# A change to a kernel

A Trainium2 kernel in raw Bass. Each change is traced through the code before it is run; then its result is given, and at the end why.

## The inputs

From the reference program:

~~~python
D_MODEL = 1024
BATCH = 1
SEQ = 1024
DEPTH = 2
DEC_BATCH = 8
DEC_SEQ = 16
PAST_LEN = 512
CHUNK = 64
N_ATTN_LAYERS = (DEPTH + 1) // 2
N_SSM_LAYERS = DEPTH // 2
EPS = 1e-6
F32 = jnp.float32
A_HEADS = 8
A_KV_HEADS = 2
A_GROUP = A_HEADS // A_KV_HEADS
HEAD_DIM = 64
A_WIDTH = A_HEADS * HEAD_DIM
KV_WIDTH = A_KV_HEADS * HEAD_DIM
WINDOW = 128
BAND_CHUNKS = WINDOW // CHUNK
ROPE_DIM = HEAD_DIM // 4
ROPE_THETA = 500000.0
ATTN_SCALE = HEAD_DIM ** -0.5
WIN_CACHE = min(WINDOW, PAST_LEN)
WIN_PROMPT = min(WINDOW, SEQ)
B_WIDTH = D_MODEL // 2
B_CONV = 3
AB_IN = A_WIDTH + 2 * KV_WIDTH + 3 * B_WIDTH
AB_OUT_IN = A_WIDTH + B_WIDTH
SSM_INNER = 2 * D_MODEL
SSM_HEADDIM = 64
SSM_HEADS = SSM_INNER // SSM_HEADDIM
SSM_GROUPS = 4
SSM_HPG = SSM_HEADS // SSM_GROUPS
SSM_STATE = 128
SSM_CONV = 4
SSM_GN = SSM_GROUPS * SSM_STATE
SSM_CONV_CH = SSM_INNER + 2 * SSM_GN
SSM_IN = 2 * SSM_INNER + 2 * SSM_GN + SSM_HEADS
D_FF = -(-8 * D_MODEL // (3 * 256)) * 256
def setup_inputs(seed: int = 0) -> dict:
    key = jax.random.key(seed)
    ks = jax.random.split(key, 26)
    NA, NS = N_ATTN_LAYERS, N_SSM_LAYERS
    def nrm(k, shape, scale):
        return jax.random.normal(k, shape, F32) * scale
    dt0 = jnp.exp(jax.random.uniform(ks[20], (NS, SSM_HEADS), F32, math.log(1e-3), math.log(1e-1)))
    return {
        'x_prompt': nrm(ks[0], (BATCH, SEQ, D_MODEL), 1.0),
        'x_sample': nrm(ks[1], (DEC_BATCH, DEC_SEQ, D_MODEL), 1.0),
        'cache_attn_k': nrm(ks[2], (NA, DEC_BATCH, WIN_CACHE, A_KV_HEADS, HEAD_DIM), 1.0),
        'cache_attn_v': nrm(ks[3], (NA, DEC_BATCH, WIN_CACHE, A_KV_HEADS, HEAD_DIM), 1.0),
        'state_sconv': nrm(ks[4], (NA, DEC_BATCH, B_CONV - 1, B_WIDTH), 1.0),
        'state_ssm_conv': nrm(ks[5], (NS, DEC_BATCH, SSM_CONV - 1, SSM_CONV_CH), 1.0),
        'state_ssm': nrm(ks[6], (NS, DEC_BATCH, SSM_HEADS, SSM_HEADDIM, SSM_STATE), 0.1),
        'norm_g': 1.0 + nrm(ks[7], (DEPTH, 4, D_MODEL), 0.05),
        'ab_w_in': nrm(ks[8], (NA, D_MODEL, AB_IN), D_MODEL ** -0.5),
        'ab_w_out': nrm(ks[9], (NA, AB_OUT_IN, D_MODEL), AB_OUT_IN ** -0.5),
        'attn_sinks': nrm(ks[10], (NA, A_HEADS), 0.5),
        'sconv_w': nrm(ks[11], (NA, B_CONV, B_WIDTH), B_CONV ** -0.5),
        'ssm_w_in': nrm(ks[12], (NS, D_MODEL, SSM_IN), D_MODEL ** -0.5),
        'ssm_conv_w': nrm(ks[13], (NS, SSM_CONV, SSM_CONV_CH), SSM_CONV ** -0.5),
        'ssm_conv_b': nrm(ks[14], (NS, SSM_CONV_CH), 0.02),
        'ssm_dt_bias': dt0 + jnp.log(-jnp.expm1(-dt0)),
        'ssm_a_log': jnp.log(jax.random.uniform(ks[15], (NS, SSM_HEADS), F32, 1.0, 16.0)),
        'ssm_d': 1.0 + nrm(ks[16], (NS, SSM_HEADS), 0.1),
        'ssm_norm_g': 1.0 + nrm(ks[17], (NS, SSM_INNER), 0.05),
        'ssm_w_out': nrm(ks[18], (NS, SSM_INNER, D_MODEL), SSM_INNER ** -0.5),
        'ffn_w_gate': nrm(ks[19], (DEPTH, D_MODEL, D_FF), D_MODEL ** -0.5),
        'ffn_w_up': nrm(ks[21], (DEPTH, D_MODEL, D_FF), D_MODEL ** -0.5),
        'ffn_w_down': nrm(ks[22], (DEPTH, D_FF, D_MODEL), D_FF ** -0.5),
    }
def setup_inputs(seed=0):
    import zlib
    import numpy as np
    out = dict(_drawn_inputs(seed))
    spreads = {}
    factors = {'attn_sinks': 8.0}
    for name, (base, spread) in spreads.items():
        noise = np.random.default_rng([zlib.crc32(name.encode()), seed]).standard_normal(out[name].shape)
        drawn = base * np.exp(spread * noise) if base else spread * noise
        out[name] = __import__('jax').numpy.asarray(drawn.astype(out[name].dtype))
    for name, factor in factors.items():
        out[name] = (out[name] * factor).astype(out[name].dtype)
    return out
~~~

## The kernel

This version passes the check below. Parts that the changes do not touch are left out, as marked.

~~~python
from contextlib import ExitStack
import numpy as np
import concourse.bass as bass
from concourse import mybir
F32, F16 = mybir.dt.float32, mybir.dt.float16
AF = mybir.ActivationFunctionType
ALU = mybir.AluOpType
AX_X = mybir.AxisListType.X
ds = bass.ds
P = 128
D, SEQ, STREAMS, STEP = 1024, 1024, 8, 16
T = SEQ + STREAMS * STEP
TT = T // P
BLOCKS, BW = 3, T // 3
BT = TT // BLOCKS
KD = D // P
HEADS, GROUP, HD, CHUNK = 8, 4, 64, 64
# ... lines 18 to 22 left out
SG, SHPG, SHD, SN = 4, 8, 64, 128
SHEADS = SG * SHPG
GW = SHPG * SHD
UNIT = KD * P
WSCALE = 64.0
EPS = 1e-6
# ... lines 29 to 33 left out
class Core:
    def __init__(self, nc, ctx, segments):
        self.nc, self.ctx = nc, ctx
# ... lines 37 to 39 left out
        for w, _ in segments:
# ... lines 41 to 49 left out
    def sbuf(self, name, shape, dtype, ctx=None):
        return (ctx or self.ctx).enter_context(self.nc.sbuf_tensor(name, shape, dtype))
    def psum(self, name, shape, ctx):
        return ctx.enter_context(self.nc.psum_tensor(name, shape, F32))
    def sem(self, name):
        self.stage_sems.append(self.nc.alloc_semaphore(name))
        return self.stage_sems[-1]
    def end_stage(self):
        self.nc.clear_and_free_semaphores(self.stage_sems)
        self.nc.all_engine_barrier()
        self.stage_sems = []
# ... lines 61 to 63 left out
    def load_weights(self, sp, u, i=0):
        if u >= self.starts[-1]:
            return
        (w, cols), start = self.segment_of(u)
        if u >= 2:
            sp.wait_ge(self.w_hi_ready, u - 1 + 2 * i)
            sp.wait_ge(self.w_lo_ready, u - 1 + 2 * i)
        src = w[ds(u - start + 2 * i, 1), :, :].rearrange("a p c -> (a p) c") if not isinstance(i, int) \
            else w[u - start + 2 * i, :, :]
        sp.dma_start(self.w_raw[:, u % 2, 0:cols], src).then_inc(self.w_loaded[u % 2], 16)
    def split_hi(self, act, u, i=0, acc=None, acc_value=None):
        if u >= self.starts[-1]:
            return
        cols = self.segment_of(u)[0][1]
        act.wait_ge(self.w_loaded[u % 2], 16 * (u // 2 + 1) + 16 * i)
        if acc is not None:
            act.wait_ge(acc, acc_value)
        self.nc.scalar.activation(self.w_hi[:, u % 2, 0:cols], self.w_raw[:, u % 2, 0:cols], AF.Copy,
                                  scale=WSCALE).then_inc(self.w_hi_ready, 1)
    def split_lo(self, dve, u, i=0, acc=None, acc_value=None):
        if u >= self.starts[-1]:
            return
        cols = self.segment_of(u)[0][1]
        if acc is not None:
            dve.wait_ge(acc, acc_value)
        dve.wait_ge(self.w_hi_ready, u + 1 + 2 * i)
        self.nc.vector.scalar_tensor_tensor(self.w_lo[:, u % 2, 0:cols], self.w_raw[:, u % 2, 0:cols], WSCALE,
                                            self.w_hi[:, u % 2, 0:cols], ALU.mult, ALU.subtract
                                            ).then_inc(self.w_lo_ready, 1)
# ... lines 93 to 95 left out
    def multiply(self, out, u, k_tiles, x_hi, x_lo, k0, cols, first, last, tile_ready=None):
        for k in range(k_tiles):
            if tile_ready is not None:
                tile_ready(k)
            wh = self.w_hi[:, u % 2, k * P:(k + 1) * P]
            wl = self.w_lo[:, u % 2, k * P:(k + 1) * P]
            xh, xl = x_hi[:, k0 + k, cols], x_lo[:, k0 + k, cols]
            self.nc.tensor.matmul(out, wh, xh, start=(first and k == 0), stop=False)
            self.nc.tensor.matmul(out, wh, xl, start=False, stop=False)
            mm = self.nc.tensor.matmul(out, wl, xh, start=False, stop=(last and k == k_tiles - 1))
        return mm
def blk(b):
    return slice(b * BW, (b + 1) * BW)
# ... lines 109 to 118 left out
def load_ring(c, sp, s, e):
    own = max(0, e - s - 4) // 2
    if own > 0:
        with sp.Fori(0, own) as i:
            c.load_weights(sp, s + 4, i)
            c.load_weights(sp, s + 5, i)
    for u in range(s + 4 + 2 * own, e + 4):
        c.load_weights(sp, u)
def split_u(c, eng, split, s, u, i, last, acc, per=BLOCKS):
    if last:
        n = u + 2 + 2 * i
        split(eng, n, 0, acc, per * (u + 2 * i - s + 1))
# ... lines 131 to 181 stand in the diff
                self.x_done(sp, KD)
            sp.dma_start(self.xr[:, b % 2], self.x_in[:, :, blk(b)]).then_inc(self.x_loaded[b], 16)
        half = KD // 2
        for b in range(BLOCKS):
            for k in range(2):
                self.x_done(sp, KD * b + half * (k + 1))
                sp.dma_start(self.x_out[:, k * half:(k + 1) * half, blk(b)],
                             self.c.y[:, k * half:(k + 1) * half, blk(b)]).then_inc(self.x_stored, 16)
    def x_done(self, sp, tiles):
        if self.pre:
            sp.wait_ge(self.x_ready, tiles)
        else:
            sp.wait_ge(self.x_ready, tiles // 2)
            sp.wait_ge(self.x_pool, tiles // 2)
    def sync_end(self, sp):
        if self.post:
# ... lines 198 to 221 stand in the diff
    def tile_ready(self, pe, b):
        def wait(k):
            if k < self.pool_lo:
                pe.wait_ge(self.lo_pool, self.pool_lo * b + k + 1)
# ... lines 226 to 233 stand in the diff
            root(b)
            if b + 1 < BLOCKS:
                begin(b + 1, range(3, 4))
# ... lines 237 to 258 stand in the diff
                if b:
                    if j < self.pool_lo:
                        dve.wait_ge(self.lo_pool, self.pool_lo * (b - 1) + j + 1)
# ... lines 262 to 281 stand in the diff
                if self.post:
                    act.wait_ge(self.x_ready, KD * b + j + 1)
                else:
                    act.wait_ge(self.x_loaded[b], 16)
                n = (KD - 1) * b + j - 1
                if j and n >= 4:
                    act.wait_ge(self.sum_done, n - 3)
# ... lines 289 to 303 stand in the diff
            for j in tiles:
                if j:
                    n = (KD - 1) * b + j - 1
# ... lines 307 to 309 left out
                    g.tensor_tensor(c.acc[:, blk(b)], c.acc[:, blk(b)], self.sq[:, n % 4], ALU.add
                                    ).then_inc(self.sum_done, 1)
        def finish(b):
# ... lines 313 to 316 left out
        if self.pre:
            self.in_turn(add, lambda b: None, finish)
            return
        for b in range(BLOCKS):
            for j in range(1, KD, 2):
                pool.wait_ge(self.x_loaded[b], 16)
                pool.wait_ge(self.scaled, KD * b + j + 1)
                y = c.y[:, j, blk(b)]
                g.tensor_tensor(y, y, self.xr[:, b % 2, j], ALU.add).then_inc(self.x_pool, 1)
# ... lines 326 to 352 stand in the diff
        tables = c.sbuf("rope_tables", [P, 2, T], F32, ctx)
        raw = c.sbuf("qkv_raw", [P, 3, BW], F32, ctx)
# ... lines 355 to 363 stand in the diff
        block = ctx.enter_context(nc.Block())
        def q_parts(j, b):
            lo, hi = b * BW // CHUNK, min((b + 1) * BW, SEQ) // CHUNK
            parts = [(c.q_prompt[:, lo:hi, j, :], 0, (hi - lo) * CHUNK)]
            if b == BLOCKS - 1:
                parts.append((c.q_stream[:, :, j, :], (hi - lo) * CHUNK, BW))
# ... lines 370 to 376 stand in the diff
            sp.wait_ge(v_ready, 3)
            sp.dma_start(a["kv_prompt"][0], c.k[:, SEQ - P:SEQ]).then_inc(kv_stored, 16)
            sp.dma_start(a["kv_prompt"][1], c.v[:, SEQ - P:SEQ]).then_inc(kv_stored, 16)
            sp.dma_start(a["kv_sample"][0], c.k[:, SEQ:T]).then_inc(kv_stored, 16)
            sp.dma_start(a["kv_sample"][1], c.v[:, SEQ:T]).then_inc(kv_stored, 16)
            sp.wait_ge(kv_stored, 64)
        @block.tensor
        def _(pe):
            def swap(m):
                pe.wait_ge(raw_ready, m + 1)
                if m >= 3:
# ... lines 388 to 397 stand in the diff
            swap(1)
            for j in range(1, n):
                c.weights_split(pe, s + j)
                for b in range(BLOCKS):
                    m = 3 * j + b
                    pe.wait_ge(raw_ready, m - 2)
                    c.multiply(bank[b][:, 0:BW], s + j, KD, c.x_hi, c.x_lo, 0, blk(b), True, True
                               ).then_inc(acc_ready, 1)
                    if m <= 3 * rot:
# ... lines 407 to 413 stand in the diff
                    act.wait_ge(acc_ready, m + 1)
                    if j < rot:
                        if m >= 3:
                            act.wait_ge(swap_ready, m - 2)
                            act.wait_ge(cos_done, m - 2)
                        nc.scalar.mul(raw[:, b, :], bank[b][:, 0:BW], 1 / WSCALE).then_inc(raw_ready, 1)
                    else:
                        nc.scalar.mul(c.v[:, blk(b)], bank[b][:, 0:BW], 1 / WSCALE).then_inc(v_ready, 1)
# ... lines 422 to 428 stand in the diff
                    m = 3 * j + b
                    parts = q_parts(j, b) if j < rot - 1 else [(c.k[:, blk(b)], 0, BW)]
# ... lines 431 to 433 left out
                    nc.vector.tensor_tensor(part[:, 0, m % 2, :], raw[:, b, :], tables[:, 0, blk(b)],
                                            ALU.mult).then_inc(cos_done, 1)
                    dve.wait_ge(swap_ready, m + 1)
                    nc.vector.tensor_tensor(part[:, 1, m % 2, :], swapped[b][:, 0:BW], tables[:, 1, blk(b)],
                                            ALU.mult).then_inc(sin_done, 1)
# ... lines 439 to 448 left out
        def _(pool):
            lead.gpsimd(pool)
# ... lines 451 to 459 left out
def stage_mixer(c, a, s):
    nc = c.nc
    scale = HD ** -0.5
# ... lines 463 to 465 left out
    with ExitStack() as ctx:
# ... lines 467 to 480 left out
        den_ready, inv_ready, prob_ready, pt_ready, pta_copied, ptb_copied = (
# ... lines 482 to 490 left out
        bank = [c.psum(f"cv{b}", [P, 512], ctx) for b in range(2)]
        hist_loaded, zeroed, taps_loaded = c.sem("shist_loaded"), c.sem("shist_zeroed"), c.sem("staps_loaded")
        acc_ready, gate_ready, u_ready, tap_done, gated_ready, gated_hi, gated_lo = (
            c.sem("cv_" + x) for x in ("acc", "gate", "u", "tap", "gated", "hi", "lo"))
        hist_stored = c.sem("shist_stored")
        block = ctx.enter_context(nc.Block())
# ... lines 497 to 531 left out
        def _(pe):
            def front(i):
# ... lines 534 to 540 left out
                for g in range(2):
                    half = slice(64 * g, 64 * g + 64)
                    for w in range(units):
# ... lines 544 to 546 left out
                        if step[0] == "stream":
                            pe.matmul(o[0:rows, 0:P], lhs, cache[half, 0, step[1], :], start=True, stop=True)
                            mm = pe.matmul(o[0:rows, P:P + nb], lhs, c.k[half, t0:t0 + nb], start=True, stop=True)
                        else:
                            mm = pe.matmul(o[0:rows, w * 192:w * 192 + na + nb], lhs, c.k[half, k0:k0 + na + nb],
# ... lines 552 to 555 left out
                if step[0] == "stream":
                    mm = pe.transpose(ps_v[0:nb, P:2 * P], c.v[:, t0:t0 + nb], c.ident)
                else:
                    mm = pe.transpose(ps_v[0:na, 0:P], c.v[:, k0:k0 + na], c.ident)
                    if nb:
                        mm = pe.transpose(ps_v[0:nb, P:2 * P], c.v[:, k0 + na:k0 + na + nb], c.ident)
                mm.then_inc(v_ready, 1)
            def transposes(i):
# ... lines 564 to 569 left out
                for n in range(2 * units):
                    mm = pe.transpose(ps_p[0][0:na, n * rows:(n + 1) * rows], prob[0:rows, i % 2, n, 0:na],
                                      c.ident[0:rows, 0:rows])
                    if nb:
                        mm = pe.transpose(ps_p[1][0:nb, n * rows:(n + 1) * rows], prob[0:rows, i % 2, n, na:na + nb],
                                          c.ident[0:rows, 0:rows])
                mm.then_inc(pt_ready, 1)
            def times_values(i):
# ... lines 578 to 584 left out
                for g in range(2):
                    half = slice(64 * g, 64 * g + 64)
                    for w in range(units):
# ... lines 588 to 590 left out
                        mm = pe.matmul(o, va, prob_t[0:na, i % 2, 0, n * rows:(n + 1) * rows], start=True, stop=not nb)
# ... lines 592 to 595 left out
            def project(ms):
                for m in ms:
                    c.weights_split(pe, s + m // BLOCKS)
                    if m >= 2:
                        j, kind, b = products[m - 2]
                        if kind == 1:
                            pe.wait_ge(u_ready, 4 * j + (b + 1 if b < BLOCKS - 1 else 4))
                        else:
                            pe.wait_ge((gate_ready, None, gated_ready)[kind], BLOCKS * j + b + 1)
                    c.multiply(bank[m % 2][:, 0:BW], s + m // BLOCKS, KD, c.x_hi, c.x_lo, 0, blk(m % BLOCKS),
                               True, True).then_inc(acc_ready, 1)
# ... lines 607 to 804 left out
def stage_project_y(c, tag, s, per, k_tiles, x_hi, x_lo):
    nc = c.nc
    steps = KD * per // 2
    tiles = 2 // per
    with ExitStack() as ctx:
        sq = c.sbuf(tag + "_sq", [P, 3, BW], F32, ctx)
        bank = [c.psum(f"{tag}{b}", [P, 512], ctx) for b in range(3)]
        acc_ready, y_ready, sq_ready, sum_done = (c.sem(f"{tag}_{x}") for x in ("acc", "y", "sq", "sum"))
        block = ctx.enter_context(nc.Block())
        @block.sync
        def _(sp):
            load_ring(c, sp, s, s + KD * per)
        @block.tensor
        def _(pe):
            def body(i, first, last):
                for j in range(2):
                    begins = per == 1 or j == 0
                    c.weights_split(pe, s + j, i)
                    for b in range(BLOCKS):
# ... lines 824 to 826 left out
                        c.multiply(bank[b][:, 0:BW], s + j, k_tiles, x_hi, x_lo,
                                   0 if per == 1 else j * k_tiles, blk(b), begins, per == 1 or j == 1
                                   ).then_inc(acc_ready, 1)
            run(pe, steps, body)
        @block.scalar
        def _(act):
            def body(i, first, last):
                for j in range(2):
                    if per == 1 or j == 1:
                        t = j if per == 1 else 0
                        for b in range(BLOCKS):
                            m = 3 * t + b
                            act.wait_ge(acc_ready, 3 * j + b + 1 + 6 * i)
                            nc.scalar.mul(c.y[:, ds(tiles * i + t, 1), blk(b)], bank[b][:, 0:BW].unsqueeze(1),
                                          1 / WSCALE).then_inc(y_ready, 1)
                            if not (first and m < 3):
                                act.wait_ge(sum_done, m - 2 + 3 * tiles * i)
# ... lines 844 to 848 left out
        def _(dve):
            def body(i, first, last):
                for j in range(2):
                    if per == 1 or j == 1:
                        t = j if per == 1 else 0
                        for b in range(BLOCKS):
                            m = 3 * t + b
                            dve.wait_ge(sq_ready, m + 1 + 3 * tiles * i)
                            if first and t == 0:
                                nc.vector.tensor_copy(c.acc[:, blk(b)], sq[:, b, :]).then_inc(sum_done, 1)
                            else:
                                dve.wait_ge(sum_done, m - 2 + 3 * tiles * i)
                                nc.vector.tensor_tensor(c.acc[:, blk(b)], c.acc[:, blk(b)], sq[:, b, :], ALU.add
                                                        ).then_inc(sum_done, 1)
                    split_u(c, dve, c.split_lo, s, s + j, i, last, acc_ready)
# ... lines 864 to 872 stand in the diff
            lead.sync(sp)
            lead.sync_end(sp)
        @block.tensor
        def _(pe):
            lead.tensor(pe)
        @block.scalar
        def _(act):
            lead.scalar(act)
        @block.vector
        def _(dve):
            lead.vector(dve)
        @block.gpsimd
        def _(pool):
            lead.gpsimd(pool)
def stage_gate_up(c, tag, s, mid_hi, mid_lo, post, pre, x_in, x_out):
    nc = c.nc
    with ExitStack() as ctx:
        sil = c.sbuf(tag + "_silu", [P, 3, BW], F32, ctx)
        mid = c.sbuf(tag + "_mid", [P, 3, BW], F32, ctx)
        bank = [c.psum(f"{tag}{b}", [P, 512], ctx) for b in range(6)]
        late_hi, late_lo = (x[:, FT - 18:FT, :].rearrange("p j t -> p (j t)").bitcast(F32) for x in (mid_hi, mid_lo))
# ... lines 894 to 900 stand in the diff
        def acc_at(first, j, b):
            return 2 * b + j + 1 if first else 3 * j + b + 1
        def split_next(eng, split, j, i, first, last):
            if first:
                split(eng, s + j + 2, 0, acc_ready, 5 + j)
            else:
                split_u(c, eng, split, s, s + j, i, last, acc_ready)
        @block.sync
        def _(sp):
            lead.sync(sp)
            load_ring(c, sp, s, s + 2 * FT)
# ... lines 912 to 921 stand in the diff
                    return
                for j, used in enumerate((sil_ready, mid_ready)):
                    c.weights_split(pe, s + j, i)
                    for b in range(BLOCKS):
                        pe.wait_ge(used, b - 2 + 3 * i)
                        c.multiply(bank[3 * j + b][:, 0:BW], s + j, KD, c.x_hi, c.x_lo, 0, blk(b), True, True
                                   ).then_inc(acc_ready, 1)
            run(pe, FT, body)
        @block.scalar
        def _(act):
            lead.scalar(act)
            def body(i, first, last):
                for b in range(BLOCKS):
                    act.wait_ge(acc_ready, acc_at(first, 0, b) + 6 * i)
# ... lines 936 to 946 left out
        def _(dve):
            lead.vector(dve)
            def body(i, first, last):
                split_next(dve, c.split_lo, 0, i, first, last)
                for b in range(BLOCKS):
                    dve.wait_ge(acc_ready, acc_at(first, 1, b) + 6 * i)
# ... lines 953 to 955 left out
                    nc.vector.scalar_tensor_tensor(mid[:, b, :], bank[3 + b][:, 0:BW], 1 / WSCALE, sil[:, b, :],
                                                   ALU.mult, ALU.mult).then_inc(mid_ready, 1)
# ... lines 958 to 960 left out
        def _(pool):
            lead.gpsimd(pool)
            with pool.Fori(0, FT) as i:
                for b in range(BLOCKS):
                    pool.wait_ge(hi_ready, b + 1 + 3 * i)
                    nc.gpsimd.tensor_tensor(mid_lo[:, ds(i, 1), blk(b)], mid[:, b, :].unsqueeze(1),
                                            mid_hi[:, ds(i, 1), blk(b)], ALU.subtract).then_inc(lo_ready, 1)
# ... lines 968 to 975 left out
class SSM:
    def __init__(self, c, ctx):
        shape = [P, TT, SHEADS]
        self.dt, self.ea, self.dend = (c.sbuf("ssm_" + n, shape, F32, ctx) for n in ("dt", "ea", "dend"))
        self.chunk_decay = c.sbuf("ssm_chunk_decay", [P, SEQ // P, SHEADS], F32, ctx)
        self.stream_decay = c.sbuf("ssm_stream_decay", [P, STREAMS, SHEADS], F32, ctx)
        self.d = c.sbuf("ssm_d", [P, SHEADS], F32, ctx)
        self.da_hi, self.da_lo = (c.sbuf("ssm_" + n, shape, F16, ctx) for n in ("da_hi", "da_lo"))
        self.tri_strict = c.sbuf("ssm_tri_strict", [P, P], F16, ctx)
def stage_dt(c, a, s, m, x_in, x_out):
    nc, n = c.nc, TT * SHEADS
    np_ = SEQ // P * SHEADS
    with ExitStack() as ctx:
        rows = c.sbuf("ssm_rows", [P, 3, SHEADS], F32, ctx)
        neg_a = c.sbuf("ssm_neg_a", [P, SHEADS], F32, ctx)
        work = c.sbuf("ssm_work", [P, 6, n], F32, ctx)
        dta = c.sbuf("ssm_dta", [P, TT, SHEADS], F32, ctx)
        by_s = c.sbuf("ssm_by_stream", [P, STREAMS, SHEADS], F32, ctx)
        ps_dt, ps_cum, ps_tot, ps_str = (c.psum("dt_" + x, [P, 512], ctx) for x in ("raw", "cum", "tot", "str"))
        rows_loaded, acc_ready, sums_ready = c.sem("ssm_rows_loaded"), c.sem("dt_acc"), c.sem("dt_sums")
        neg_abs, exp_done, u_ready, ln_done, da_ready, a_ready = (
# ... lines 997 to 1003 stand in the diff
            return t[:, :, :].rearrange("p a b -> p (a b)")
        def w(k):
            return work[:, k, :]
        @block.sync
        def _(sp):
            sp.dma_start(rows[:, :, :], a["ssm_rows"]).then_inc(rows_loaded, 16)
            lead.sync(sp)
            load_ring(c, sp, s, s + 1)
            lead.sync_end(sp)
        @block.tensor
        def _(pe):
# ... lines 1015 to 1022 stand in the diff
                        ready(k)
                        xh, xl = (x[:, k, t * P:(t + 1) * P] for x in (c.x_hi, c.x_lo))
                        pe.matmul(out, xh, wh[:, k, :], start=(k == 0), stop=False)
                        pe.matmul(out, xl, wh[:, k, :], start=False, stop=False)
                        mm = pe.matmul(out, xh, wl[:, k, :], start=False, stop=(k == KD - 1))
                    if t == TT - 1:
                        mm.then_inc(acc_ready, 1)
# ... lines 1030 to 1039 left out
        def _(dve):
# ... lines 1041 to 1043 left out
            dve.wait_ge(acc_ready, 1)
            bias = rows[:, 0, :].unsqueeze(1).to_broadcast([P, TT, SHEADS])
            v.scalar_tensor_tensor(w(0).rearrange("p (a b) -> p a b", a=TT),
                                   ps_dt[:, 0:n].rearrange("p (a b) -> p a b", a=TT), 1 / WSCALE, bias,
                                   ALU.mult, ALU.add).then_inc(step, 1)
            dve.wait_ge(step, 1)
            v.tensor_scalar(w(1), w(0), -1.0, None, ALU.mult).then_inc(step, 1)
# ... lines 1051 to 1054 left out
            v.tensor_scalar(w(3), w(2), 1.0, None, ALU.add).then_inc(u_ready, 1)
            dve.wait_ge(u_ready, 1)
            v.tensor_scalar(w(4), w(3), -1.0, None, ALU.add).then_inc(step, 1)
# ... lines 1058 to 1104 left out
        def _(pool):
            lead.gpsimd(pool)
def stage_ssm(c, a, s, m):
# ... lines 1108 to 1110 left out
    with ExitStack() as ctx:
# ... lines 1112 to 1117 left out
        gains = sb("gains", [P, SG * 4])
# ... lines 1119 to 1126 left out
        sq = flat[:, 0:3 * BW].rearrange("p (b n) -> p b n", b=3)
        SLOTS = 4
        state = sb("state", [P, SLOTS, GW])
        ssq, root, inv = sb("ssq", [P, TT]), sb("root", [P, TT]), sb("inv", [P, TT])
# ... lines 1131 to 1135 left out
        sem = lambda name: c.sem("ss_" + name)
# ... lines 1137 to 1147 left out
        root_ready, inv_ready, yn_ready, t_ready, ghi_ready, glo_ready = (
            sem(x) for x in ("root_ready", "inv_ready", "yn", "t", "ghi", "glo"))
# ... lines 1150 to 1153 left out
        block = ctx.enter_context(nc.Block())
        def chunk(t):
            return slice(t * P, (t + 1) * P)
        def wait_ge(engine, semaphore, value):
            if not isinstance(value, int) or value > 0:
                engine.wait_ge(semaphore, value)
        def each_group(engine, body, end=None):
# ... lines 1161 to 1170 left out
        END = n_units
# ... lines 1172 to 1239 left out
            def project(g, j, blocks=range(BLOCKS)):
                for b in blocks:
                    wait_ge(pe, pad_ready, 4 * (j - 1) + (b + 1 if b < 2 else 4) + 4 * n_conv * g)
                    c.multiply(conv_bank[b][:, 0:BW], s + j, KD, c.x_hi, c.x_lo, 0, blk(b), True, True
                               ).then_inc(conv_acc, 1)
# ... lines 1245 to 1508 left out
        def _(dve):
# ... lines 1510 to 1653 left out
            def end():
# ... lines 1655 to 1745 left out
def build(nc, a):
    c_ctx = ExitStack()
    with c_ctx as ctx:
# ... lines 1749 to 1752 left out
        c.x_hi, c.x_lo = c.sbuf("x_hi", [P, KD, T], F16), c.sbuf("x_lo", [P, KD, T], F16)
        c.y = c.sbuf("y", [P, KD, T], F32)
        c.acc = c.sbuf("acc", [P, T], F32)
        c.eps = c.sbuf("eps", [P, 1], F32)
        c.consts = c.sbuf("consts", [P, len(MATRICES) * P + STREAMS], F32)
        c.gains = c.sbuf("gains", [P, 2 * 4 * KD], F32)
        (c.ident, c.ones, c.swap, c.tri_incl, c.tri_strict, c.tri_block, c.block_ones) = (
            c.consts[:, n * P:(n + 1) * P] for n in range(len(MATRICES)))
# ... lines 1761 to 1768 stand in the diff
                q = c.y[:, 0:4, :].rearrange("p j t -> p (j t)")
                c.q_prompt = q[:, 0:4 * SEQ].rearrange("p (n j q) -> p n j q", j=4, q=CHUNK)
                c.q_stream = q[:, 4 * SEQ:4 * T].rearrange("p (n j q) -> p n j q", j=4, q=STEP)
                c.k, c.v = c.y[:, 4, :], c.y[:, 5, :]
                stage_qkv(c, a, 0)
                c.end_stage()
# ... lines 1775 to 1806 left out
def _rope():
    half = ROPE // 2
    inv = np.power(np.float32(500000.0), -np.arange(half, dtype=np.float32) / np.float32(half)).astype(np.float32)
# ... lines 1810 to 1822 left out
def _group_order(w):
    x, b, c = np.split(w, [SG * GW, SG * GW + SG * SN], axis=-1)
    lead = w.shape[:-1]
# ... lines 1826 to 1849 left out
    both = np.zeros((P, 2, 8), np.float32)
# ... lines 1851 to 1887 left out
    sp = r["new_state_prompt"].T.reshape(1, 1, SHEADS, SHD, SN)
# ... lines 1889 to 1903 left out
~~~

## The check

Each version is built for the chip and then run in the instruction-level simulator with its race detector on. The run must end, and the outputs must be finite and agree with the reference within bounds. A version can fail by a data race, a semaphore race, a deadlock, NaN or inf, wrong values, a read of memory that it has not written, or a refusal by the build. The simulator fills memory that was never written with NaN and refuses most reads of bytes that still belong to an earlier tile.

## Change 1, to the kernel above

~~~diff
--- before.py
+++ after.py
@@ -131,51 +131,51 @@
     else:
         split(eng, u + 2, i, acc, per * (u - s + 1) + 2 * per * i)
 class Rms:
-    def __init__(self, c, ctx, tag, bank, column, spread):
-        self.c, self.bank, self.column, self.spread_banks = c, bank, column, spread
+    def __init__(self, c, ctx, tag, banks):
+        self.c, self.banks = c, banks
         self.sum_ready, self.root_ready, self.inv_ready, self.spread_ready = (
             c.sem(f"{tag}_{x}") for x in ("sum_ready", "root_ready", "inv_ready", "spread_ready"))
         self.root = c.sbuf(tag + "_root", [P, TT], F32, ctx)
         self.inv = c.sbuf(tag + "_inv", [P, TT], F32, ctx)
-    def sums(self, pe, tiles):
-        for t in tiles:
-            mm = pe.matmul(self.bank[:, self.column + t:self.column + t + 1], self.c.acc[:, t * P:(t + 1) * P],
+    def sums(self, pe, b):
+        for k, t in enumerate(tiles_of(b)):
+            mm = pe.matmul(self.banks[b][:, BW + k:BW + k + 1], self.c.acc[:, t * P:(t + 1) * P],
                            self.c.ones[:, 0:1], start=True, stop=True)
         mm.then_inc(self.sum_ready, 1)
-    def roots(self, act, tiles, done):
-        act.wait_ge(self.sum_ready, done)
-        lo, hi = tiles[0], tiles[-1] + 1
-        self.c.nc.scalar.activation(self.root[:, lo:hi], self.bank[:, self.column + lo:self.column + hi], AF.Sqrt,
+    def roots(self, act, b):
+        act.wait_ge(self.sum_ready, b + 1)
+        self.c.nc.scalar.activation(self.root[:, BT * b:BT * (b + 1)], self.banks[b][:, BW:BW + BT], AF.Sqrt,
                                     bias=self.c.eps[:, 0:1], scale=MODEL_SCALE).then_inc(self.root_ready, 1)
-    def inverses(self, dve, tiles, done):
-        dve.wait_ge(self.root_ready, done)
-        lo, hi = tiles[0], tiles[-1] + 1
-        self.c.nc.vector.reciprocal(self.inv[:, lo:hi], self.root[:, lo:hi]).then_inc(self.inv_ready, 1)
+    def inverses(self, dve, b):
+        dve.wait_ge(self.root_ready, b + 1)
+        cols = slice(BT * b, BT * (b + 1))
+        self.c.nc.vector.reciprocal(self.inv[:, cols], self.root[:, cols]).then_inc(self.inv_ready, 1)
     def spread(self, pe, b):
         for k in range(BT):
-            mm = pe.matmul(self.spread_banks[b][:, k * P:(k + 1) * P],
+            mm = pe.matmul(self.banks[b][:, k * P:(k + 1) * P],
                            self.inv[:, BT * b + k:BT * b + k + 1].to_broadcast([P, P]), self.c.ident,
                            start=True, stop=True)
         mm.then_inc(self.spread_ready, 1)
 def tiles_of(b):
     return range(BT * b, BT * (b + 1))
 class Lead:
-    def __init__(self, c, ctx, tag, post, pre, x_in, x_out, bank, spread, bufs, pool_lo=5):
+    def __init__(self, c, ctx, tag, post, pre, x_in, x_out, banks, bufs, pool_lo=5):
         self.c, self.post, self.pre, self.x_in, self.x_out, self.pool_lo = c, post, pre, x_in, x_out, pool_lo
         self.xr, self.sq, self.h = bufs
         self.x_loaded = [c.sem(f"{tag}_x_loaded{b}") for b in range(BLOCKS)]
         if post:
-            self.rms_y = Rms(c, ctx, tag + "_post", bank, 0, spread)
+            self.rms_y = Rms(c, ctx, tag + "_post", banks)
             self.scaled, self.x_ready, self.x_stored = (c.sem(f"{tag}_{x}") for x in ("scaled", "x_ready", "x_stored"))
             self.x_pool = c.sem(tag + "_x_pool")
         if pre:
-            self.rms_x = Rms(c, ctx, tag + "_pre", bank, 16, spread)
+            self.rms_x = Rms(c, ctx, tag + "_pre", banks)
             self.sq_ready, self.sum_done, self.h_ready, self.hi_ready, self.lo_pool, self.lo_dve = (
                 c.sem(f"{tag}_{x}") for x in ("sq", "sum", "h", "hi", "lo_pool", "lo_dve"))
-    def sync(self, sp):
+    def sync(self, sp, between=None):
         if not self.post:
             for b in range(BLOCKS):
                 sp.dma_start(self.c.y[:, :, blk(b)], self.x_in[:, :, blk(b)]).then_inc(self.x_loaded[b], 16)
+                between(b)
             return
         for b in range(BLOCKS):
             if b == 2:
@@ -198,24 +198,32 @@
             sp.wait_ge(self.x_stored, 16 * 2 * BLOCKS)
     def tensor(self, pe, work=None):
         if self.post:
-            self.rms_y.sums(pe, range(TT))
-            pe.wait_ge(self.rms_y.inv_ready, 1)
             for b in range(BLOCKS):
+                self.rms_y.sums(pe, b)
+            for b in range(BLOCKS):
+                pe.wait_ge(self.rms_y.inv_ready, b + 1)
                 self.rms_y.spread(pe, b)
         if not self.pre:
             return
         self.sums(pe, 0)
         self.spread(pe, 0)
         for b in range(BLOCKS):
-            work(b, 0)
-            if b + 1 < BLOCKS:
-                self.sums(pe, b + 1)
-            work(b, 1)
-            if b + 1 < BLOCKS:
+            work(b, 0, self.tile_ready(pe, b))
+            if b + 1 == BLOCKS:
+                work(b, 1, None)
+                return
+            self.sums(pe, b + 1)
+            spread_done = []
+            def between(k):
+                if k == KD // 2:
+                    self.spread(pe, b + 1)
+                    spread_done.append(b)
+            work(b, 1, between)
+            if not spread_done:
                 self.spread(pe, b + 1)
     def sums(self, pe, b):
         pe.wait_ge(self.sum_done, (KD - 1) * (b + 1))
-        self.rms_x.sums(pe, tiles_of(b))
+        self.rms_x.sums(pe, b)
     def spread(self, pe, b):
         pe.wait_ge(self.rms_x.inv_ready, b + 1)
         self.rms_x.spread(pe, b)
@@ -226,8 +234,10 @@
             else:
                 pe.wait_ge(self.lo_dve, (KD - self.pool_lo) * b + k - self.pool_lo + 1)
         return wait
-    def in_turn(self, begin, root, finish):
+    def in_turn(self, begin, root, finish, early=None):
         begin(0, range(KD))
+        if early is not None:
+            early()
         for b in range(BLOCKS):
             if b + 1 < BLOCKS:
                 begin(b + 1, range(0, 3))
@@ -237,22 +247,30 @@
             finish(b)
             if b + 1 < BLOCKS:
                 begin(b + 1, range(4, KD))
-    def vector(self, dve):
+    def vector(self, dve, early=None):
         v, c = self.c.nc.vector, self.c
+        def scale(b, j):
+            y = c.y[:, j, blk(b)]
+            v.scalar_tensor_tensor(y, y, c.gain(*self.post, j), self.rms_y.banks[b][:, 0:BW],
+                                   ALU.mult, ALU.mult).then_inc(self.scaled, 1)
+        def add_x(b, j):
+            if not self.pre and j % 2:
+                return
+            y = c.y[:, j, blk(b)]
+            dve.wait_ge(self.x_loaded[b], 16)
+            dve.wait_ge(self.scaled, KD * b + j + 1)
+            v.tensor_tensor(y, y, self.xr[:, b % 2, j], ALU.add).then_inc(self.x_ready, 1)
         def residual(b, tiles):
-            for j in tiles if self.post else ():
-                n = KD * b + j + 1
-                y = c.y[:, j, blk(b)]
-                dve.wait_ge(self.rms_y.spread_ready, b + 1)
-                v.scalar_tensor_tensor(y, y, c.gain(*self.post, j), self.rms_y.spread_banks[b][:, 0:BW],
-                                       ALU.mult, ALU.mult).then_inc(self.scaled, 1)
-                if not self.pre and j % 2:
-                    continue
-                dve.wait_ge(self.x_loaded[b], 16)
-                dve.wait_ge(self.scaled, n)
-                v.tensor_tensor(y, y, self.xr[:, b % 2, j], ALU.add).then_inc(self.x_ready, 1)
+            if not self.post:
+                return
+            dve.wait_ge(self.rms_y.spread_ready, b + 1)
+            for j in tiles:
+                scale(b, j)
+                if j > tiles[0]:
+                    add_x(b, j - 1)
+            add_x(b, tiles[-1])
         def root(b):
-            self.rms_x.inverses(dve, tiles_of(b), b + 1)
+            self.rms_x.inverses(dve, b)
         def finish(b):
             dve.wait_ge(self.rms_x.spread_ready, b + 1)
             for j in range(KD):
@@ -262,20 +280,20 @@
                     else:
                         dve.wait_ge(self.lo_dve, (KD - self.pool_lo) * (b - 1) + j - self.pool_lo + 1)
                 v.scalar_tensor_tensor(self.h[:, j], c.y[:, j, blk(b)], c.gain(*self.pre, j),
-                                       self.rms_x.spread_banks[b][:, 0:BW], ALU.mult, ALU.mult
+                                       self.rms_x.banks[b][:, 0:BW], ALU.mult, ALU.mult
                                        ).then_inc(self.h_ready, 1)
             for j in range(self.pool_lo, KD):
                 dve.wait_ge(self.hi_ready, KD * b + j + 1)
                 v.tensor_tensor(c.x_lo[:, j, blk(b)], self.h[:, j], c.x_hi[:, j, blk(b)], ALU.subtract
                                 ).then_inc(self.lo_dve, 1)
-        if self.post:
-            self.rms_y.inverses(dve, range(TT), 1)
+        for b in range(BLOCKS) if self.post else ():
+            self.rms_y.inverses(dve, b)
         if self.pre:
-            self.in_turn(residual, root, finish)
+            self.in_turn(residual, root, finish, early)
         else:
             for b in range(BLOCKS):
                 residual(b, range(KD))
-    def scalar(self, act):
+    def scalar(self, act, early=None):
         a, c = self.c.nc.scalar, self.c
         def square(b, tiles):
             for j in tiles:
@@ -289,15 +307,15 @@
                 out = self.sq[:, n % 4] if j else c.acc[:, blk(b)]
                 a.activation(out, c.y[:, j, blk(b)], AF.Square).then_inc(self.sq_ready, 1)
         def root(b):
-            self.rms_x.roots(act, tiles_of(b), b + 1)
+            self.rms_x.roots(act, b)
         def finish(b):
             for j in range(KD):
                 act.wait_ge(self.h_ready, KD * b + j + 1)
                 a.copy(c.x_hi[:, j, blk(b)], self.h[:, j]).then_inc(self.hi_ready, 1)
-        if self.post:
-            self.rms_y.roots(act, range(TT), 1)
+        for b in range(BLOCKS) if self.post else ():
+            self.rms_y.roots(act, b)
         if self.pre:
-            self.in_turn(square, root, finish)
+            self.in_turn(square, root, finish, early)
     def gpsimd(self, pool):
         g, c = self.c.nc.gpsimd, self.c
         def add(b, tiles):
@@ -326,27 +344,6 @@
 def lead_buffers(c, ctx, tag, x_in=True):
     xr = c.sbuf(tag + "_xr", [P, 2, KD, BW], F32, ctx) if x_in else None
     return xr, c.sbuf(tag + "_sq", [P, 4, BW], F32, ctx), c.sbuf(tag + "_h", [P, KD, BW], F32, ctx)
-def stage_load(c, a):
-    nc = c.nc
-    with ExitStack() as ctx:
-        consts_loaded, eps_set = c.sem("consts_loaded"), c.sem("eps_set")
-        block = ctx.enter_context(nc.Block())
-        @block.sync
-        def _(sp):
-            sp.dma_start(c.consts[:, :], a["consts"]).then_inc(consts_loaded, 16)
-            sp.dma_start(c.gains[:, :], a["norm_g"]).then_inc(consts_loaded, 16)
-            load_ring(c, sp, -4, 0)
-            sp.wait_ge(consts_loaded, 32)
-        @block.scalar
-        def _(act):
-            c.split_hi(act, 0)
-            c.split_hi(act, 1)
-        @block.vector
-        def _(dve):
-            nc.vector.memset(c.eps[:, :], EPS).then_inc(eps_set, 1)
-            c.split_lo(dve, 0)
-            c.split_lo(dve, 1)
-            dve.wait_ge(eps_set, 1)
 def stage_qkv(c, a, s):
     nc, n, rot = c.nc, 6, 5
     with ExitStack() as ctx:
@@ -355,9 +352,10 @@
         part = c.sbuf("rope_parts", [P, 2, 2, BW], F32, ctx)
         bank = [c.psum(f"qkv{b}", [P, 512], ctx) for b in range(3)]
         swapped = [c.psum(f"swapped{b}", [P, 512], ctx) for b in range(3)]
-        lead = Lead(c, ctx, "n0_lead", None, (0, 0), a["x"], None, c.psum("n0_sum", [P, 512], ctx), swapped,
+        lead = Lead(c, ctx, "n0_lead", None, (0, 0), a["x"], None, swapped,
                     lead_buffers(c, ctx, "n0", False), pool_lo=2)
         tables_loaded, kv_stored = c.sem("tables_loaded"), c.sem("kv_stored")
+        consts_loaded, eps_set = c.sem("consts_loaded"), c.sem("eps_set")
         acc_ready, raw_ready, swap_ready, v_ready = (c.sem(x) for x in
                                                      ("qkv_acc", "qkv_raw_ready", "qkv_swapped", "v_ready"))
         cos_done, sin_done, rope_done = c.sem("rope_cos"), c.sem("rope_sin"), c.sem("rope_done")
@@ -370,7 +368,16 @@
             return parts
         @block.sync
         def _(sp):
-            lead.sync(sp)
+            def constants_and_weights(b):
+                if b == 0:
+                    sp.dma_start(c.consts[:, :], a["consts"]).then_inc(consts_loaded, 16)
+                    sp.dma_start(c.gains[:, :], a["norm_g"]).then_inc(consts_loaded, 16)
+                    c.load_weights(sp, 0)
+                if b == 1:
+                    c.load_weights(sp, 1)
+            lead.sync(sp, constants_and_weights)
+            c.load_weights(sp, 2)
+            c.load_weights(sp, 3)
             sp.dma_start(tables[:, :, :], a["rope"]).then_inc(tables_loaded, 16)
             load_ring(c, sp, s, s + n)
             sp.wait_ge(rope_done, 3 * rot)
@@ -388,10 +395,11 @@
                     pe.wait_ge(sin_done, m - 2)
                 pe.matmul(swapped[m % 3][:, 0:BW], c.swap, raw[:, m % 3, :], start=True,
                           stop=True).then_inc(swap_ready, 1)
-            def first_unit(b, part):
+            def first_unit(b, part, hook):
                 if part == 0:
-                    c.multiply(bank[b][:, 0:BW], s, KD, c.x_hi, c.x_lo, 0, blk(b), True, True,
-                               lead.tile_ready(pe, b)).then_inc(acc_ready, 1)
+                    c.multiply(bank[b][:, 0:BW], s, KD, c.x_hi, c.x_lo, 0, blk(b), True, True, hook
+                               ).then_inc(acc_ready, 1)
+            pe.wait_ge(consts_loaded, 32)
             c.weights_split(pe, s)
             lead.tensor(pe, first_unit)
             swap(0)
@@ -407,7 +415,8 @@
                         swap(m - 1)
         @block.scalar
         def _(act):
-            lead.scalar(act)
+            act.wait_ge(eps_set, 1)
+            lead.scalar(act, lambda: (c.split_hi(act, 0), c.split_hi(act, 1)))
             for j in range(n):
                 for b in range(BLOCKS):
                     m = 3 * j + b
@@ -422,7 +431,9 @@
                 c.split_hi(act, s + j + 2, 0, acc_ready, 3 * (j + 1))
         @block.vector
         def _(dve):
-            lead.vector(dve)
+            nc.vector.memset(c.eps[:, :], EPS).then_inc(eps_set, 1)
+            dve.wait_ge(consts_loaded, 32)
+            lead.vector(dve, lambda: (c.split_lo(dve, 0), c.split_lo(dve, 1)))
             dve.wait_ge(tables_loaded, 16)
             for j in range(n):
                 for b in range(BLOCKS if j < rot else 0):
@@ -864,9 +875,8 @@
             run(dve, steps, body)
 def stage_final(c, a, x_in):
     with ExitStack() as ctx:
-        bank = c.psum("end_sum", [P, 512], ctx)
-        spread = [c.psum(f"end_spread{b}", [P, 512], ctx) for b in range(BLOCKS)]
-        lead = Lead(c, ctx, "end", (1, 3), None, x_in, a["y_out"], bank, spread, lead_buffers(c, ctx, "end"))
+        banks = [c.psum(f"end_spread{b}", [P, 512], ctx) for b in range(BLOCKS)]
+        lead = Lead(c, ctx, "end", (1, 3), None, x_in, a["y_out"], banks, lead_buffers(c, ctx, "end"))
         block = ctx.enter_context(c.nc.Block())
         @block.sync
         def _(sp):
@@ -894,7 +904,7 @@
         xr = late_hi[:, 0:2 * KD * BW].rearrange("p (a j t) -> p a j t", a=2, j=KD)
         sq = late_lo[:, 0:4 * BW].rearrange("p (k t) -> p k t", k=4)
         h = late_lo[:, 4 * BW:(4 + KD) * BW].rearrange("p (j t) -> p j t", j=KD)
-        lead = Lead(c, ctx, tag + "_lead", post, pre, x_in, x_out, c.psum(tag + "_sum", [P, 512], ctx), bank[3:6], (xr, sq, h))
+        lead = Lead(c, ctx, tag + "_lead", post, pre, x_in, x_out, bank[3:6], (xr, sq, h))
         acc_ready, sil_ready, mid_ready, hi_ready, lo_ready = (
             c.sem(f"{tag}_{x}") for x in ("acc", "sil", "mid", "hi", "lo"))
         block = ctx.enter_context(nc.Block())
@@ -912,10 +922,10 @@
             lead.sync_end(sp)
         @block.tensor
         def _(pe):
-            def first_step(b, j):
+            def first_step(b, j, hook):
                 c.weights_split(pe, s + j)
-                c.multiply(bank[3 * j + b][:, 0:BW], s + j, KD, c.x_hi, c.x_lo, 0, blk(b), True, True,
-                           lead.tile_ready(pe, b) if j == 0 else None).then_inc(acc_ready, 1)
+                c.multiply(bank[3 * j + b][:, 0:BW], s + j, KD, c.x_hi, c.x_lo, 0, blk(b), True, True, hook
+                           ).then_inc(acc_ready, 1)
             def body(i, first, last):
                 if first:
                     lead.tensor(pe, first_step)
@@ -997,7 +1007,7 @@
             c.sem("dt_" + x) for x in ("neg_abs", "exp", "u", "ln", "da", "a"))
         da_split = c.sem("dt_da_split")
         step, diff_ready, decays = c.sem("dt_step"), c.sem("dt_diff"), c.sem("dt_decays")
-        lead = Lead(c, ctx, "dt_lead", (0, 3), (1, 0), x_in, x_out, c.psum("dt_lead_sum", [P, 512], ctx),
+        lead = Lead(c, ctx, "dt_lead", (0, 3), (1, 0), x_in, x_out,
                     [ps_cum, ps_tot, ps_str], lead_buffers(c, ctx, "dt"))
         block = ctx.enter_context(nc.Block())
         def flat(t):
@@ -1015,8 +1025,7 @@
             c.weights_split(pe, s)
             wh = c.w_hi[:, s % 2, 0:KD * SHEADS].rearrange("p (k h) -> p k h", k=KD)
             wl = c.w_lo[:, s % 2, 0:KD * SHEADS].rearrange("p (k h) -> p k h", k=KD)
-            def project(b, part):
-                ready = lead.tile_ready(pe, b)
+            def project(b, part, ready):
                 for t in tiles_of(b) if part == 0 else ():
                     out = ps_dt[:, t * SHEADS:(t + 1) * SHEADS]
                     for k in range(KD):
@@ -1761,8 +1770,6 @@
         c.stream_mask = c.consts[:, len(MATRICES) * P:]
         c.gain = lambda layer, which, j: c.gains[:, (layer * 4 + which) * KD + j:(layer * 4 + which) * KD + j + 1]
         x1, x2, x3 = a["x1"], a["x2"], a["x3"]
-        stage_load(c, a)
-        c.end_stage()
         with ExitStack() as mixer:
             c.cat_hi, c.cat_lo = (c.sbuf(n, [P, KD, T], F16, mixer) for n in ("cat_hi", "cat_lo"))
             with ExitStack() as heads:
~~~

### Trace

1. Hunks in order.
- Rms: sums move into columns `BW:BW+BT` (384:387) of `banks[b]`; roots and inverses run per block.
- `Lead.sync` gains `between(b)`.
- `Lead.tensor`: post sums per block; the pre spread of b+1 moves inside `work(b, 1, between)`.
- `in_turn`, `vector`, `scalar` gain `early`; `residual` lags `add_x` one tile behind `scale`.
- `stage_load` removed; its DMAs, the eps memset and the splits of units 0 and 1 move into `stage_qkv`, with `consts_loaded`, `eps_set`.
- `first_unit`, `first_step`, `project` take a hook.
- The separate sum banks of final, gate_up and dt are dropped.

2. Waits that leave with `stage_load`: `consts_loaded >= 32`, `eps_set`, and the barrier in `end_stage`. PE and DVE now wait `consts_loaded >= 32`; ACT waits `eps_set >= 1` before the Sqrt bias read. `ones`, `ident`, `swap` are read by PE and `gains` by DVE, both behind the wait. Only the final value 32 is waited on, so two DMAs on one semaphore are safe.

3. Weight ring in `stage_qkv`, s=0. SP issues x0, consts, gains, unit 0, x1, unit 1, x2, then unit 2 (waits `w_hi_ready >= 1`, `w_lo_ready >= 1`), unit 3 (>= 2), then the rope tables. ACT runs `begin(0, range(8))`, then `split_hi` 0 and 1, waiting `w_loaded[0] >= 16`, `w_loaded[1] >= 16`. Does the semaphore race with unit 2's increment? Unit 2 is issued only after `w_hi_ready >= 1`, so no. DVE's `begin(0)` returns at once (no post), then `split_lo` waits `w_hi_ready >= 1, 2`. PE's `weights_split(pe, 0)` (body left out) comes before the lead; ACT's squares of block 0 need only `eps_set`, `x_loaded[0]` and the pool's `sum_done`, none from PE. No cycle forms. `between` is only called when `post` is empty, which is only this stage.

4. Qkv banks `swapped[b]`. PE sums(b) write `[384:387]`; ACT `roots` reads behind `sum_ready >= b+1`; `spread(b)` waits `inv_ready >= b+1`, which follows `root_ready`, so the ACT read has completed before PE writes the bank again. DVE `finish(b)` reads behind `spread_ready >= b+1`. `first_unit` ignores part 1, so `spread_done` is empty and spread(b+1) follows. Each group is a single `start=True, stop=True` matmul, so cleared bits do no harm. Later `swap(0)`, `swap(1)` follow all tile_ready waits of block 2, which imply every `h_ready`.

5. Post norm on shared banks. PE writes sums 0,1,2 into three different banks; ACT reads bank b behind `sum_ready >= b+1` while PE writes bank b+1. Spread b waits `inv_ready >= b+1`. ACT's square j=0 overwrites `c.acc[:, blk(b)]` behind `x_ready`, which follows spread and so the post sums. Pre sums(b) write banks[b] behind `sum_done >= 7(b+1)`, which needs square (b,7), which needs `x_ready >= 8b+8`, hence all eight `scale(b, j)` reads of the bank are complete. Ordered throughout.

6. `residual` reordering. For b=1 the calls are tiles 0..2, 3, 4..7. Tiles 0..2: scale0, scale1, add0, scale2, add1, add2. Tile 3 alone: scale3, then `add_x(b, tiles[-1])`. `scaled` and `x_ready` still count in j order, and `add_x` waits `scaled >= KD*b+j+1`. `tiles[0]` on a `range` is valid. In the final stage odd j return early and the pool adds them behind `scaled`; `x_ready` counts 4 per block, matching `tiles // 2`.

7. Gate_up, first step. PE order: work(0,0) into bank[0]; sums(1) into bank[4]; work(0,1) into bank[3], with spread(1) into bank[4] at k=4; work(1,0); sums(2) into bank[5]; work(1,1) into bank[4], spread(2) into bank[5] at k=4; work(2,0); work(2,1) into bank[5].
Does the mid-group spread clear the open group's bits? The Trainium skill, "PSUM — Partial Sum Buffer", states that `first_mm` clears only the bank holding the output; the spread targets bank[4+b] while the group is in bank[3+b]. Safe.
Does work(b,1) overwrite bank[3+b] while DVE still reads the spread? work(b,0) waits tile_ready for k=0..7, and `lo_pool`/`lo_dve` for tile 7 follow `hi_ready`, which follows `h_ready >= 8b+8`. All reads done.
Does work(b,1) collide with ACT's root read of bank[3+b]? That read precedes spread(b), already issued behind `inv_ready`. Closed.

8. Deadlock in the lead? PE at k=4 of work(0,1) waits `inv_ready >= 2`. That needs ACT root(1), reached after finish(0), begin(1, 4..7), begin(2, 0..2). begin(2, 0..2) needs `x_ready` for block 2: DVE order is begin(0), begin(1,0..2), root0, begin(1,3), finish0, begin(1,4..7), begin(2,0..2), root1. It needs `x_loaded[2]`, which SP issues after `x_done(sp, KD)`, and post spread 2, issued by PE at the start. All earlier. ACT's squares with `n >= 4` wait `sum_done >= n-3`: n=13+... for (2,1), n=14 needs 11, supplied by pool begin(1,4..7). `weights_split(pe, s+1)` needs splits made in the previous stage. The dependency set equals that of a spread placed after work(0,1), only earlier in PE order, and nothing it needs depends on `acc_ready`. `acc_at(first)` = 2b+j+1 still matches the order (0,0),(0,1),(1,0)….

9. Post inverses on DVE: `inverses(b)` for 0,1,2 come first, each behind roots, which need only the PE sums issued first. PE then spreads. No cycle.

10. Stage dt. Banks are `ps_cum, ps_tot, ps_str`; `project` writes `ps_dt` on part 0 only, and `ready` is unused on part 1, including the `None` call. Leftover sums at 384:387 sit outside the 288 or 256 columns implied by `n` and `np_`; the later matmuls on those banks are left out. They follow `acc_ready`, after the lead.

11. Closure check: `between` reads `b` and `spread_done` within the same iteration. `lead.scalar(act)` and `lead.vector(dve)` without `early` are valid. PSUM use falls by one bank per stage. Semaphores in qkv grow by two. ACT reads `c.y` block b behind `x_loaded[b]`; ACT reads no constants other than eps in this stage. The pool reads none in the printed lines. With the barrier gone, `w_hi` slot 1 is read by PE behind `weights_split(pe, s + j)`, and `split_hi(act, 2, …, acc_ready, 3)` follows the early splits in ACT order, keeping `w_hi_ready` counting in unit order; DVE likewise.

12. Weighing. No printed line gives a fault. The riskiest new access is PE's pre sum into `banks[b][:, 384:387]` in a bank DVE reads for `scale`, closed by `pe.wait_ge(self.sum_done, (KD - 1) * (b + 1))`; next is ACT's root read in that bank, closed by `pe.wait_ge(self.rms_x.inv_ready, b + 1)`. Residual risk lies in a detector treating a bank pair or the mid-group spread more strictly, or in omitted lines. The forecast is a pass.

Verdict before the run: it passes the check (chance of passing: 80 in 100).

### Result

The version passed the check.

## Why change 1 passed

A near version failed with a data race:

~~~text
PsumBankConflict: PSUM bank conflict (core 0): Activation READ(f0_gu_sum) and the earlier PE WRITE(f0_gu_sum) both use PSUM bank 6, partitions 0-31, and nothing orders them: the earlier instruction is PE instruction #2352 and engine Activation is only synchronized with PE instructions through #2346.
Prior Instruction I-4965 :  PE Matmult out=[dt.float32@f0_gu_sum_set+8:[[512, 128], [1, 1]]] in=[dt.float32@consts_set+128:[[904, 128], [1, 1]], dt.float32@acc_set+1024:[[1152, 128], [1, 128]]] start_tensor_calc=True stop_tensor_calc=True tile_size=(128, 128) tile_position=(0, 0)  update:S[f0_gu_lead_post_sum_ready]++1
[cut]
~~~

From that version to this one (the hunks that bear on the fault; 8 others are left out):

~~~diff
--- before.py
+++ after.py
@@ -132,27 +132,26 @@
         split(eng, u + 2, i, acc, per * (u - s + 1) + 2 * per * i)
 class Rms:
-    def __init__(self, c, ctx, tag, bank, column, spread):
-        self.c, self.bank, self.column, self.spread_banks = c, bank, column, spread
+    def __init__(self, c, ctx, tag, banks):
+        self.c, self.banks = c, banks
         self.sum_ready, self.root_ready, self.inv_ready, self.spread_ready = (
             c.sem(f"{tag}_{x}") for x in ("sum_ready", "root_ready", "inv_ready", "spread_ready"))
         self.root = c.sbuf(tag + "_root", [P, TT], F32, ctx)
         self.inv = c.sbuf(tag + "_inv", [P, TT], F32, ctx)
-    def sums(self, pe, tiles):
-        for t in tiles:
-            mm = pe.matmul(self.bank[:, self.column + t:self.column + t + 1], self.c.acc[:, t * P:(t + 1) * P],
+    def sums(self, pe, b):
+        for k, t in enumerate(tiles_of(b)):
+            mm = pe.matmul(self.banks[b][:, BW + k:BW + k + 1], self.c.acc[:, t * P:(t + 1) * P],
                            self.c.ones[:, 0:1], start=True, stop=True)
         mm.then_inc(self.sum_ready, 1)
-    def roots(self, act, tiles, done):
-        act.wait_ge(self.sum_ready, done)
-        lo, hi = tiles[0], tiles[-1] + 1
-        self.c.nc.scalar.activation(self.root[:, lo:hi], self.bank[:, self.column + lo:self.column + hi], AF.Sqrt,
+    def roots(self, act, b):
+        act.wait_ge(self.sum_ready, b + 1)
+        self.c.nc.scalar.activation(self.root[:, BT * b:BT * (b + 1)], self.banks[b][:, BW:BW + BT], AF.Sqrt,
                                     bias=self.c.eps[:, 0:1], scale=MODEL_SCALE).then_inc(self.root_ready, 1)
-    def inverses(self, dve, tiles, done):
-        dve.wait_ge(self.root_ready, done)
-        lo, hi = tiles[0], tiles[-1] + 1
-        self.c.nc.vector.reciprocal(self.inv[:, lo:hi], self.root[:, lo:hi]).then_inc(self.inv_ready, 1)
+    def inverses(self, dve, b):
+        dve.wait_ge(self.root_ready, b + 1)
+        cols = slice(BT * b, BT * (b + 1))
+        self.c.nc.vector.reciprocal(self.inv[:, cols], self.root[:, cols]).then_inc(self.inv_ready, 1)
     def spread(self, pe, b):
         for k in range(BT):
-            mm = pe.matmul(self.spread_banks[b][:, k * P:(k + 1) * P],
+            mm = pe.matmul(self.banks[b][:, k * P:(k + 1) * P],
                            self.inv[:, BT * b + k:BT * b + k + 1].to_broadcast([P, P]), self.c.ident,
                            start=True, stop=True)
@@ -161,14 +160,14 @@
     return range(BT * b, BT * (b + 1))
 class Lead:
-    def __init__(self, c, ctx, tag, post, pre, x_in, x_out, bank, spread, bufs, pool_lo=5):
+    def __init__(self, c, ctx, tag, post, pre, x_in, x_out, banks, bufs, pool_lo=5):
         self.c, self.post, self.pre, self.x_in, self.x_out, self.pool_lo = c, post, pre, x_in, x_out, pool_lo
         self.xr, self.sq, self.h = bufs
         self.x_loaded = [c.sem(f"{tag}_x_loaded{b}") for b in range(BLOCKS)]
         if post:
-            self.rms_y = Rms(c, ctx, tag + "_post", bank, 0, spread)
+            self.rms_y = Rms(c, ctx, tag + "_post", banks)
             self.scaled, self.x_ready, self.x_stored = (c.sem(f"{tag}_{x}") for x in ("scaled", "x_ready", "x_stored"))
             self.x_pool = c.sem(tag + "_x_pool")
         if pre:
-            self.rms_x = Rms(c, ctx, tag + "_pre", bank, 16, spread)
+            self.rms_x = Rms(c, ctx, tag + "_pre", banks)
             self.sq_ready, self.sum_done, self.h_ready, self.hi_ready, self.lo_pool, self.lo_dve = (
                 c.sem(f"{tag}_{x}") for x in ("sq", "sum", "h", "hi", "lo_pool", "lo_dve"))
@@ -201,5 +200,5 @@
         if self.post:
             for b in range(BLOCKS):
-                self.rms_y.sums(pe, tiles_of(b))
+                self.rms_y.sums(pe, b)
             for b in range(BLOCKS):
                 pe.wait_ge(self.rms_y.inv_ready, b + 1)
@@ -225,5 +224,5 @@
     def sums(self, pe, b):
         pe.wait_ge(self.sum_done, (KD - 1) * (b + 1))
-        self.rms_x.sums(pe, tiles_of(b))
+        self.rms_x.sums(pe, b)
     def spread(self, pe, b):
         pe.wait_ge(self.rms_x.inv_ready, b + 1)
@@ -315,5 +314,5 @@
                 a.copy(c.x_hi[:, j, blk(b)], self.h[:, j]).then_inc(self.hi_ready, 1)
         for b in range(BLOCKS) if self.post else ():
-            self.rms_y.roots(act, tiles_of(b), b + 1)
+            self.rms_y.roots(act, b)
         if self.pre:
             self.in_turn(square, root, finish, early)
@@ -907,5 +905,5 @@
         sq = late_lo[:, 0:4 * BW].rearrange("p (k t) -> p k t", k=4)
         h = late_lo[:, 4 * BW:(4 + KD) * BW].rearrange("p (j t) -> p j t", j=KD)
-        lead = Lead(c, ctx, tag + "_lead", post, pre, x_in, x_out, c.psum(tag + "_sum", [P, 512], ctx), bank[3:6], (xr, sq, h))
+        lead = Lead(c, ctx, tag + "_lead", post, pre, x_in, x_out, bank[3:6], (xr, sq, h))
         acc_ready, sil_ready, mid_ready, hi_ready, lo_ready = (
             c.sem(f"{tag}_{x}") for x in ("acc", "sil", "mid", "hi", "lo"))
~~~

The change makes the post-norm run per block: PE issues `self.rms_y.sums(pe, b)` for b = 0, 1, 2 back to back, and ACT's `roots` waits only for `sum_ready >= b + 1`. ACT's read of block b is therefore unordered against PE's writes for later blocks.

In the near version all sums sat in one bank, `c.psum(tag + "_sum", [P, 512], ctx)`. The message names `f0_gu_sum`, bank 6. The prior matmul reads `acc_set+1024` and writes `f0_gu_sum_set+8`: tile 8, the last of block 2. ACT is synchronized through #2346, six matmuls short of #2352, so the reader is likely block 0's Sqrt, reading columns 0:3. The Trainium skill, "PSUM — Partial Sum Buffer", states that two engines on one bank × quadrant collide even at disjoint columns; the message applies the same rule. The original kernel shared that bank safely because `self.rms_y.sums(pe, range(TT))` incremented once, after all nine matmuls.

This version writes `self.banks[b][:, BW + k:BW + k + 1]`, one bank per block, columns 384:387. PE's next write to that bank, `spread`, waits `inv_ready >= b + 1`, which follows the root read. The pre sums wait `sum_done >= (KD - 1) * (b + 1)`, after DVE's eight `scale` reads, by a chain that passes through the pool's waits in lines left out. A chip run: not run.

The trace in hindsight. Step 5 decided it: the post sums go to three different banks, so ACT reads bank b while PE writes others, and `spread` waits `inv_ready`. Step 12 ranked the pre sum first, while the near version failed on the post sums against ACT's root read. Step 3 rested on the omitted body of `weights_split` and on omitted pool waits; steps 5, 8 and 12 on omitted pool waits; step 10 on omitted matmuls into `ps_cum`, `ps_tot`, `ps_str`. The result settles, for the simulator, the doubts about the mid-group spread and the omitted lines.

To carry over. When one semaphore increment after a group of matmuls is split into per-block increments, check that the reader released by the first increment shares no PSUM bank × quadrant with the matmuls still to come, whatever the columns, unless PE waits for that reader before it issues them. If the data moves into a bank already in use, trace a wait to each earlier reader of that bank.
